# A change to a kernel

A Trainium2 kernel in raw Bass. Each change is traced through the code before it is run; then its result is given, and at the end why.

## The inputs

From the reference program:

~~~python
D_MODEL = 1024
BATCH = 1
SEQ = 256
DEPTH = 2
GRID_W = 64
CTX_LEN = 256
N_EVEN = (DEPTH + 1) // 2
N_ODD = DEPTH // 2
HEAD_DIM = 64
ATTN_HEADS = 8
KV_HEADS = 2
GQA_GROUP = ATTN_HEADS // KV_HEADS
WINDOW = 128
ATTN_BLOCK = 128
ROPE_BASE = 10000.0
GMLP_GROUPS = 8
GMLP_DIM = 64
CHUNK = 128
Q_W = ATTN_HEADS * HEAD_DIM
KV_W = KV_HEADS * HEAD_DIM
A_W = GMLP_GROUPS * GMLP_DIM
IN_W = Q_W + 2 * KV_W + 2 * A_W
MIX_W = Q_W + A_W
POOL_WINDOWS = (2, 4, 8, 16)
POOL_GROUPS = 4
POOL_DIM = D_MODEL // POOL_GROUPS
PEER_HEADS = 8
PEER_NKEYS = 128
PEER_EXPERTS = PEER_NKEYS * PEER_NKEYS
PEER_TOPK = 16
PEER_DKEY = 256
PEER_DHALF = PEER_DKEY // 2
PEER_BLOCK = 128
N_MOD = 6
EPS = 1e-6
DEPTH_2 = 1
NSA_HEADS = 8
NSA_KV_GROUPS = 2
NSA_HEADS_PER_GROUP = NSA_HEADS // NSA_KV_GROUPS
NSA_HEAD_DIM = 64
CMP_BLOCK = 32
CMP_STRIDE = 16
CMP_RATIO = CMP_BLOCK // CMP_STRIDE
CMP_HIDDEN = 256
SLC_BLOCK = 64
SLC_TOPK = 16
WINDOW_2 = 512
Q_BLOCK = 128
GLA_HEADS = 4
GLA_KEY_DIM = 64
def setup_inputs(seed=0):
    out = dict(first_inputs(seed))
    for name, value in second_inputs(seed + 1).items():
        if name != "x":
            out[name + "_2"] = value
    return out
def setup_inputs(seed=0):
    import zlib
    import numpy as np
    out = dict(_drawn_inputs(seed))
    spreads = {}
    factors = {'attn_sink': 8.0,
     'gmlp_b_s': 3.473,
     'pool_scale': 3.291,
     'cmp_pos_k_2': 64.0,
     'cmp_b1_k_2': 64.0,
     'cmp_b2_k_2': 64.0,
     'cmp_pos_v_2': 31.231,
     'cmp_b1_v_2': 28.04,
     'cmp_b2_v_2': 28.212,
     'gla_norm_g_2': 7.335,
     'b_grp_2': 28.96,
     'b_exp_2': 14.339,
     'g_final_2': 8.439,
     'cmp_w1_k_2': 3.696,
     'cmp_w2_k_2': 3.507,
     'g_ffn_2': 4.641}
    for name, (base, spread) in spreads.items():
        noise = np.random.default_rng([zlib.crc32(name.encode()), seed]).standard_normal(out[name].shape)
        drawn = base * np.exp(spread * noise) if base else spread * noise
        out[name] = __import__('jax').numpy.asarray(drawn.astype(out[name].dtype))
    for name, factor in factors.items():
        out[name] = (out[name] * factor).astype(out[name].dtype)
    return out
~~~

## The kernel

This version passes the check below. Parts that the changes do not touch are left out, as marked.

~~~python
from contextlib import ExitStack
import concourse.bass as bass
import numpy as np
from concourse import mybir
F32 = mybir.dt.float32
U32 = mybir.dt.uint32
I32 = mybir.dt.int32
ALU = mybir.AluOpType
ACT = mybir.ActivationFunctionType
AX = mybir.AxisListType.X
P = 128
T = 256
NT = T // P
D = 1024
KT = D // P
# ... lines 16 to 18 left out
RING = 4
# ... lines 20 to 22 left out
HEAD = 16
# ... lines 24 to 37 left out
COL_AT, COL_W = offsets([
    ("c", 8), ("cctx", 8), ("b_a", 2), ("bs", 8), ("posk", 16), ("posv", 16), ("wsT", 1024), ("keysT", 512),
    ("w2k", 128), ("w2v", 128), ("wr", 288), ("wa2", 256)])
ROW_AT, ROW_W = offsets([
# ... lines 42 to 48 left out
FIRST = (0, 2, 1, 3)
# ... lines 50 to 63 left out
    return sum(NT if name in TILED else 1 for name in earlier) + (t if tag in TILED else 0) + 1
def query_no(l, s):
    return 9 * l + s + 2
def normed(tag, n):
    return NT * NORMS.index(tag) + n
def turned(tag, n):
    return 4 * TURNS.index(tag) + n
# ... lines 71 to 85 stand in the diff
    return GROUPS * l + (n - GSLOTS) // PER + 1
# ... lines 87 to 89 left out
def shape_constants():
# ... lines 91 to 108 left out
    row, col = (t // 64).astype(np.float32), (t % 64).astype(np.float32)
# ... lines 110 to 138 left out
def program(nc, a, out):
    ctx = ExitStack()
    with ctx:
# ... lines 142 to 147 left out
        S = Sems()
        const = sb("const", [P, CONST_W])
        cols = sb("cols", [P, COL_W])
        rows = sb("rows", [P, ROW_W])
# ... lines 152 to 155 left out
        hT = sb("hT", [P, KT, T])
# ... lines 157 to 160 left out
        bank = [ctx.enter_context(nc.psum_tensor(f"bank{i}", [P, 512], F32)) for i in range(8)]
# ... lines 162 to 186 left out
        ones = cst("ones")
        band = cst("band").rearrange("p (k g t) -> p k g t", k=NT, g=4)
        wsT = col("wsT").rearrange("p (g q) -> p g q", g=8)
        keysT = col("keysT").rearrange("p (l s n) -> p l s n", l=2, s=2)
        wr = col("wr").rearrange("p (k n) -> p k n", k=KT)
        cv = Carve(0)
# ... lines 193 to 200 stand in the diff
        qk = m1(NT, 640)
# ... lines 202 to 210 left out
        tmp1 = m1(NT * 320)
# ... lines 212 to 222 stand in the diff
        G_arena = pe_(4, 2 * D)
# ... lines 224 to 228 left out
        qb = pe_(4, 4, P)
        gx = qb.rearrange("p a b c -> p (a b c)")[:, 0:D].rearrange("p (a b) -> p a b", a=2)
        s16 = [pe_(16, P), gvec[:, :, :].rearrange("p a b -> p (a b)").rearrange("p (a b) -> p a b", b=P)]
# ... lines 232 to 251 left out
        def dealt(name, c, k=KT):
            chunks = DEALT[name]
            at = k * sum(n for _, n in chunks[:c])
            return a[name][:, at:at + k * chunks[c][1]].rearrange("p (k n) -> p k n", k=k)
        loads, slots, freed, wat = [], [], [], {}
        turn = list(range(RING))
        def enter(load, used, k=None):
            turn.append(turn.pop(0 if k is None else turn.index(k)))
            slots.append(turn[-1])
            loads.append(load)
            freed.append(used)
        def stream(tag, aps, used, places=None):
            wat[tag] = len(loads)
            for c, ap in enumerate(aps):
                enter(ap, used(c), places and places[c])
        lent = {}
        def lend(l):
# ... lines 269 to 271 left out
            for k in lent[l]:
                turn.remove(k)
        def regain(l, at):
            turn[at:at] = lent[l]
# ... lines 276 to 294 stand in the diff
        stream("w1k", [dealt("cmp_w1_k_2", 0, 16)], lambda c: ("hid", 1))
        stream("w1v", [dealt("cmp_w1_v_2", 0, 16)], lambda c: ("hid", 2))
        stream("in2_fill", [dealt("w_in_2", c) for c in Z_ORDER[3:8]], lambda i: ("pin2", 2 * i + 8))
        stream("nsa", [dealt("w_proj_nsa_2", 0, 4)], lambda c: ("branch", 4))
        stream("in2_last", [dealt("w_in_2", c) for c in Z_ORDER[8:10]], lambda i: ("pin2", 2 * i + 18))
# ... lines 300 to 309 stand in the diff
                if i >= first:
                    return wat[tag] + i - first
        def slot(i):
            _, k, n = loads[i].shape
            return ring[:, slots[i], 0:k * n].rearrange("p (k n) -> p k n", k=k)
        w_landed = [S[f"w_landed{i}"] for i in range(RING)]
        def wait_weight(eng, i):
            eng.wait_ge(w_landed[slots[i]], 16 * sum(loads[j] is not None and slots[j] == slots[i] for j in range(i + 1)))
# ... lines 318 to 402 left out
        def flat(ap):
            return ap.rearrange("p a b -> p (a b)")
        block = ctx.enter_context(nc.Block())
        @block.sync
        def _(sp):
# ... lines 408 to 417 stand in the diff
                sp.dma_start(gvec[:, i % 2, :], a["gains"][i:i + 1, :].to_broadcast([P, D])).then_inc(g_landed[i % 2], 16)
            def load_weight(i):
                earlier = [j for j in range(i) if slots[j] == slots[i]]
                if earlier:
                    sem, value = freed[earlier[-1]]
                    sp.wait_ge(S[sem], value)
                sp.dma_start(slot(i), loads[i]).then_inc(w_landed[slots[i]], 16)
            def load_weights(tag, n):
                for i in range(wat[tag], wat[tag] + n):
                    load_weight(i)
# ... lines 428 to 436 left out
            sp.dma_start(ctxn, a["ctx"].rearrange("(t p) d -> p t d", p=P)).then_inc(S["in_ctx"], 16)
            load_weight(wat["in1"])
            load_weight(wat["in1"] + 1)
# ... lines 440 to 484 stand in the diff
            load_weights("in2_fill", 5)
            load_weights("nsa", 1)
# ... lines 487 to 504 left out
        def _(pool):
            for l in range(2):
                for n in range(PICKS * NT):
# ... lines 508 to 512 left out
                    elif n % (2 * HEAD) == 0:
                        pool.wait_ge(S["idx_ready"], 9 * l + n // (2 * HEAD) + 2)
# ... lines 515 to 522 stand in the diff
                        out=gslot(l, n), out_offset=None, in_=a["experts"],
# ... lines 524 to 526 left out
        def _(act_):
# ... lines 528 to 549 left out
            def transposes_out(tag, dst=hT):
                for g in range(4):
# ... lines 552 to 565 stand in the diff
            root_table()
            def first_out(i):
                act_.wait_ge(S["modp"], i + 1)
                act_.activation(mparts[:, i], bank[i % 2][:, :], ACT.Copy).then_inc(S["modp_ev"], 1)
                act_.wait_ge(S["mod"], i + 1)
                c = FIRST[i]
                act_.activation(flat(mod)[:, 512 * c:512 * c + 512], bank[2 + i % 2][:, :], ACT.Copy).then_inc(S["mod_ev"], 1)
# ... lines 573 to 643 left out
            def peer(l):
                tag = f"t2_{l}"
                def enter(t):
                    act_.wait_ge(S["x_mix"], NT * l + t + 1)
                    tile_sum(x, h, t)
                    tile_root(f"n2_{l}", t)
                def turned_out(g):
                    act_.wait_ge(S["turned"], turned(tag, g + 1))
                    act_.activation(hT[:, 4 * (g % 2):4 * (g % 2) + 4, P * (g // 2):P * (g // 2) + P],
                                    bank[g][:, :].rearrange("p (k t) -> p k t", k=4), ACT.Copy).then_inc(S["turned_ev"], 1)
                def query_out(s):
                    act_.wait_ge(S["pq"], query_no(l, s))
                    act_.activation(flat(qb[:, s % 4]), bank[4 + s % 2][:, :], ACT.Copy).then_inc(S["pq_ev"], 1)
                def head_out(hh):
                    act_.wait_ge(S["pq"], 9 * l + hh + 1)
# ... lines 659 to 668 stand in the diff
                def gate_out(m, head=1):
# ... lines 670 to 672 left out
                    act_.activation(part, part, ACT.Exp).then_inc(S["gate_exp"], 1)
# ... lines 674 to 687 stand in the diff
                    act_.wait_ge(S["down_used"], GROUPS * l + j + 1)
# ... lines 689 to 699 left out
                for j in range(GROUPS):
# ... lines 701 to 704 left out
                    if j - 3 in QUERIED:
                        score_out(QUERIED[j - 3])
                    if j == 4:
# ... lines 708 to 718 stand in the diff
                    if l == 0 and (g, i) == (13, 0):
# ... lines 720 to 878 left out
        def _(v):
            link = Chain(v, S["dve_chain"])
            def bc(ap, axis, n):
                ap = ap.unsqueeze(axis)
                shape = list(ap.shape)
                shape[axis] = n
                return ap.to_broadcast(shape)
# ... lines 886 to 906 left out
            def add_tile(t, banks, gain, tag, done):
                for c in range(2):
                    v.wait_ge(S[tag], 2 * t + c + 1)
                    part = x[:, t, 512 * c:512 * c + 512]
                    link(v.tensor_tensor(gt[:, c], bank[banks[c]][:, :], gain[:, 512 * c:512 * c + 512], ALU.mult))
                    ins = v.tensor_tensor(part, part, gt[:, c], ALU.add)
                    if c:
                        ins.then_inc(S[done], 1)
                    else:
                        link(ins)
# ... lines 917 to 951 left out
                v.tensor_copy(both[:, :, k:k + 1], cols[:, 8 * k:8 * k + 8].rearrange("p (a b) -> p a b", b=1)).then_inc(S["cB"], 1)
            v.tensor_copy(cwin[:, :, 31:32], cols[:, 0:8].rearrange("p (a b) -> p a b", b=1)).then_inc(S["cB"], 1)
# ... lines 954 to 960 left out
            for half in range(2):
                v.wait_ge(S["mod_ev"], 2 * half + 2)
                scale = by_half(mod[:, 1], half)
# ... lines 964 to 1064 left out
            def out1(it):
# ... lines 1066 to 1072 left out
                v.tensor_tensor(heads[:, 2 * (it % 2):2 * (it % 2) + 2],
                                bank[6][:, 256 * (it % 2):256 * (it % 2) + 256].rearrange("p (a j d) -> p a j d", a=2, j=2),
                                bc(by_pair_out(ast[:, 5]), 3, 64), ALU.mult).then_inc(S["attn_o"], 1)
            softmax1(0)
            softmax1(1)
# ... lines 1078 to 1091 stand in the diff
            gain_into(mod[:, 4], "norm2_0").then_inc(S["gain_used"], 1)
            v.wait_ge(S["gain_used"], 2)
            def peer(l):
                def start(t):
                    v.wait_ge(S["x_mix"], NT * l + t + 1)
                    tile_mean(f"n2_{l}", t)
# ... lines 1098 to 1111 stand in the diff
                        for hh in range(h0, h1):
                            ins = v.tensor_tensor(cand[:, hh].rearrange("p (a b) -> p a b", a=16),
# ... lines 1114 to 1148 left out
                def down(g):
                    t, hh = g // 8, g % 8
                    for k in range(HEAD):
                        row = gslot(l, HEAD * g + k)[:, 0:D]
# ... lines 1153 to 1171 left out
                            gates(g // 2 + 1)
                def add_experts(t):
                    v.wait_ge(S["up_used"], GROUPS * l + GROUPS // NT * (t + 1))
                    v.wait_ge(S["pq_ev"], query_no(l, 7))
                    for c in range(2):
                        link(v.tensor_tensor(gx[:, c], bank[2 * t + c][:, :], mod[:, 5, 512 * c:512 * c + 512], ALU.mult))
# ... lines 1178 to 1188 stand in the diff
                        tile_mean("n1_1", 0)
                    if l == 0 and g == 14:
                        v.wait_ge(S["mod_ev"], 16 + 6)
                        gain_into(mod[:, 1], "norm1_1").then_inc(S["gain_used"], 1)
                        pool_scale = wait_gain(v, "pool")
                        v.tensor_tensor(mod[:, 2], mod[:, 2], pool_scale, ALU.mult).then_inc(S["gain_used"], 1)
# ... lines 1195 to 1216 left out
# ... lines 1217 to 1223 stand in the diff
                link(v.tensor_scalar(ang[:, i], cst("inv"), posf[:, i:i + 1], None, ALU.mult))
# ... lines 1225 to 1271 left out
            for t in range(NT):
                link(rope2(qr[:, t, 0:512], z[:, t, Z_Q:Z_Q + 512], rtmp[:, 0:256], 4, t))
# ... lines 1274 to 1279 stand in the diff
            b2k = rows[0:64, ROW_AT["b2k"][0]:ROW_AT["b2k"][0] + 64]
            b2v = rows[0:64, ROW_AT["b2v"][0]:ROW_AT["b2v"][0] + 64]
# ... lines 1282 to 1387 left out
            for i, n in enumerate(HALVES):
                b_first, b_later = halves(flat_b, n)
                first, later = halves(decays[i], n)
# ... lines 1391 to 1405 left out
            for i, n in enumerate(HALVES):
                v.wait_ge(S["lev_exp"], i + 1)
                first, later = halves(decays[i], n)
# ... lines 1409 to 1572 left out
        def _(pe):
            def bc(ap, axis, n):
                ap = ap.unsqueeze(axis)
                shape = list(ap.shape)
                shape[axis] = n
                return ap.to_broadcast(shape)
            def accumulate(dst, pairs):
                for i, (lhsT, rhs) in enumerate(pairs):
                    ins = pe.matmul(dst, lhsT, rhs, start=i == 0, stop=i == len(pairs) - 1)
                return ins
            def tile(ap, t):
                return ap[:, P * t:P * t + P]
# ... lines 1585 to 1587 left out
            def transposes(tag, src, ready, per=1):
                for g in range(4):
# ... lines 1590 to 1594 left out
                    for q in range(4):
# ... lines 1596 to 1609 stand in the diff
                    c, t = k // 2, k % 2
                    if k % 2 == 0:
                        wait_weight(pe, first + c)
# ... lines 1613 to 1615 left out
                    accumulate(bank[4 + k % 4][:, 0:widths[c]], [(tile(hT[:, i], t), w[:, i]) for i in range(KT)]).then_inc(
                        S[tag], 1)
            def quartered(dst, column, w):
                for k in range(2):
                    for j in range(4):
# ... lines 1621 to 1639 stand in the diff
                wait_weight(pe, wat["mod0"] + i)
                if i >= 2:
                    pe.wait_ge(S["modp_ev"], i - 1)
                quartered(bank[i % 2], lambda q: both[:, q], slot(wat["mod0"] + i)).then_inc(S["modp"], 1)
            def first_total(i):
                pe.wait_ge(S["modp_ev"], i + 1)
                if i >= 2:
                    pe.wait_ge(S["mod_ev"], i - 1)
                row = 32 * FIRST[i]
# ... lines 1649 to 1651 left out
            def context_total(i):
# ... lines 1653 to 1656 left out
                row = 32 * FIRST[i]
# ... lines 1658 to 1666 left out
            def in_tiles(*tiles):
                for k in tiles:
                    i, n = wat["in1"] + k // 2, INC[k // 2][1]
                    if k % 2 == 0:
                        wait_weight(pe, i)
                    if k == 3:
                        pe.wait_ge(S["pin1_ev"], 1)
                    elif k == 4:
                        pe.wait_ge(S["a_s_ev"], 4)
                    elif k > 4:
                        pe.wait_ge(S["pin1_ev"], k)
                    accumulate(bank[IN_BANK[k]][:, 0:n], [(tile(hT[:, q], k % 2), slot(i)[:, q]) for q in range(KT)]).then_inc(
# ... lines 1679 to 1690 stand in the diff
            first_part(0)
            pe.wait_ge(S["in_modb"], 64)
# ... lines 1693 to 1701 left out
            pe.wait_ge(S["turned_ev"], turned("t1_0", 4))
            in_tiles(0)
# ... lines 1704 to 1709 stand in the diff
            pe.wait_ge(S["rope1"], 2)
# ... lines 1711 to 1715 left out
            pe.wait_ge(S["turned_ev"], turned("tctx", 4))
# ... lines 1717 to 1724 stand in the diff
                pe.transpose(tile(bank[2], t), qk[:, t, 512:640], ident)
# ... lines 1726 to 1753 left out
            def value1(k):
# ... lines 1755 to 1762 left out
                accumulate(bank[6][:, at:at + 64], [(pT[:, k % 2, b], vals[b]) for b in range(4)]).then_inc(S["a_pv"], 1)
# ... lines 1764 to 1770 stand in the diff
                turn1(4 * it)
                if it < 3:
                    scores1(it + 1, 3)
                for p in range(4):
# ... lines 1775 to 1790 stand in the diff
                gmlp_mix(t)
            pe.wait_ge(S["rows_made"], 1)
            pe.wait_ge(S["a_s_ev"], 16)
            pe.wait_ge(S["pin1_ev"], 8)
            for r in range(8):
                if r >= 4:
                    pe.wait_ge(S["mod_ev"], 8 + r - 3)
                pe.matmul(bank[r % 4][:, :], rows_of(r), mrows, start=True, stop=True).then_inc(S["mod"], 1)
            pe.wait_ge(S["mod_ev"], 16)
# ... lines 1800 to 1806 stand in the diff
                    ins = pe.matmul(bank[4 + k // 2][:, 256 * (k % 2):256 * (k % 2) + 256], tile(h[:, t], k), band[:, t, k // 2],
                                    start=t == 0 and k % 2 == 0, stop=t == NT - 1, skip_group_check=True)
                    if t == NT - 1:
                        ins.then_inc(S["operands"], 1)
            def peer(l):
                tag, ready = f"t2_{l}", f"n2_{l}"
                def turn(t):
                    pe.wait_ge(S["normed"], normed(ready, t + 1))
                    for half in range(2):
                        g = 2 * t + half
                        for q in range(4):
# ... lines 1818 to 1836 stand in the diff
                        ins = pe.matmul(tile(bank[6 + s % 2], k), qb[:, s % 4, k], keysT[:, l, k % 2], start=True, stop=True)
                    ins.then_inc(S["ps"], 1)
                def first_query(hh):
                    i = wat[f"wq{l}"]
                    if hh == 0:
                        wait_weight(pe, i)
                        pe.wait_ge(S["turned_ev"], turned(tag, 2))
                    for k in range(2):
                        ins = accumulate(tile(bank[4 + hh], k),
# ... lines 1846 to 1869 stand in the diff
                    if l == 0 and (g, i) == (BLOCKS - 1, 0):
                        pe.wait_ge(S["mod_ev"], 16 + 10)
# ... lines 1872 to 1874 left out
                    for k in range(PER):
                        row = gslot(l, PER * j + k)[:, D:2 * D]
# ... lines 1877 to 1883 left out
                    if j in QUARTERS:
                        quarter(*QUARTERS[j])
                    if (g, i) == (SHADOW, 7):
# ... lines 1887 to 1899 stand in the diff
            pool_bands(1)
            wait_weight(pe, wat["pool"])
# ... lines 1902 to 2101 left out
            for t in range(NT):
                pe.wait_ge(S["AT"], 2 + 2 * len(HALVES))
                for q in range(2):
                    for c in (2 * t, 2 * t + 1):
                        if c:
                            pe.matmul(bank[t][:, 256 * q:256 * q + 256], QZ[:, q, c], st[:, c, q], start=c in (1, 2), stop=False,
                                      skip_group_check=True)
# ... lines 2109 to 2137 left out
            with pe.If(crowded == 0):
# ... lines 2139 to 2153 left out
                def combine(i):
                    pe.wait_ge(S["ysb_made"], 2 * (i + 1))
                    pe.wait_ge(S["selT_made"], i + 1)
                    for t in range(NT):
                        for c in range(2):
                            ins = pe.matmul(bank[4 + 2 * t + c][:, :], selT[:, t], ysb[:, c], start=i == 0, stop=i == PAIRS - 1,
                                            skip_group_check=True)
# ... lines 2161 to 2213 left out
_ROWS = {"sink": "attn_sink", "glag": "gla_norm_g_2", "b1k": "cmp_b1_k_2", "b1v": "cmp_b1_v_2", "b2k": "cmp_b2_k_2",
# ... lines 2215 to 2235 left out
    cols = np.concatenate([part[n] for n in COL_AT], 1)
    row = {n: f[_ROWS[n]].reshape(-1) for n in _ROWS}
    row["brt"] = np.concatenate([f["b_grp_2"][0], f["b_exp_2"][0]])
    rows = np.concatenate([row[n] for n in ROW_AT])[None]
# ... lines 2240 to 2266 left out
~~~

## The check

Each version is built for the chip and then run in the instruction-level simulator with its race detector on. The run must end, and the outputs must be finite and agree with the reference within bounds. A version can fail by a data race, a semaphore race, a deadlock, NaN or inf, wrong values, a read of memory that it has not written, or a refusal by the build. The simulator fills memory that was never written with NaN and refuses most reads of bytes that still belong to an earlier tile.

## Change 1, to the kernel above

~~~diff
--- before.py
+++ after.py
@@ -71,15 +71,14 @@
 OPERANDS = {"tq1": 2, "pctx": 2, "tk1": 1, "ppool": 8, "tkc": 2, "th1": 1, "tq2": 4, "tnsa": 2, "tgla": 3, "tkd": 2, "tgo": 2}
 SHADOW = 4
 STEPS = 15
-HIDDEN = [range(10), range(10, 12)]
-EARLY = 3
-QUARTERS = {3 * (i // 2) + i % 2: (2 + (EARLY + i) // 4, (EARLY + i) % 4) for i in range(24 - EARLY)}
+ROWS = 16
+LATE = [{SHADOW: 8, SHADOW + 1: 9}, {SHADOW: 10, SHADOW + 1: 11}]
+TOTALS = [{SHADOW + 1 + c: c for c in range(10)}, {9: 10, 10: 11}]
+QUERY = [(0, 0), (1, 0), (0, 1), (1, 1), (2, 0), (3, 0), (2, 1), (3, 1)]
+QUARTERS = {3 * (i // 2) + i % 2: (3 + i // 4, i % 4) for i in range(20)}
 QUERIED = {j: s for j, (s, k) in QUARTERS.items() if k == 3}
 def selections(l, m, head=1):
     return 9 * l + (m + 1 if m else head) + 1
-def hidden(l, g):
-    c = HIDDEN[l].start + g - SHADOW
-    return [c] if c in HIDDEN[l] else []
 PER = 2
 GROUPS = PICKS * NT // PER
 def slot_free(l, n):
@@ -193,8 +192,7 @@
         mod = cv(6, D)
         m1 = Carve(cv.at)
         hflat = hT.rearrange("p a b -> p (a b)")
-        cB = hflat[:, 0:256].rearrange("p (a b) -> p a b", a=KT)
-        mpart = hflat[:, 512:1536].rearrange("p (a b) -> p a b", a=2)
+        cwin2 = hflat[:, 0:504].rearrange("p (k n) -> p k n", k=KT)
         proj = m1(NT, 1792)
         mixcat = m1(NT, D)
         mparts = mixcat.rearrange("p a (b n) -> p (a b) n", b=2)
@@ -212,11 +210,11 @@
         gst = m1(5, NT * 8)
         asts = [m1(6, 4) for _ in range(2)]
         modb = arena[:, ARENA - 512:ARENA]
-        modb1 = hflat[:, 1536:2048]
         assert m1.at <= ARENA - 512
         own = cst("band")
         cwin = own[:, 0:504].rearrange("p (k n) -> p k n", k=KT)
         mbias, mrows = own[:, 512:1024], own[:, 1024:1536]
+        mrows1 = rows[:, 8:520]
         both = own[:, 1536:1792].rearrange("p (k n) -> p k n", k=KT)
         pat = cst("pat")
         pe_ = Carve(cv.at)
@@ -276,19 +274,25 @@
         stream("mod0", [dealt("mod_w_0", c) for c in FIRST], lambda i: ("modp", i + 1))
         stream("in1", [dealt("attn_in_w", c) for c in range(4)],
                lambda c: (("pin1", 2), ("operands", operand("pctx", 2)), ("pin1", 6), ("pin1", 8))[c])
-        stream("mod0_rest", [dealt("mod_w_0", c) for c in range(4, 12)], lambda i: ("modp", 4 + i + 1), (0, 1, 0, 1, 0, 2, 1, 3))
-        stream("out1", [dealt("attn_out_w", c) for c in range(2)], lambda c: ("pout1", 3 + c), (0, 2))
-        stream("wq0", [dealt("peer_w_q_0", c) for c in range(3)], lambda c: ("pq", query_no(0, 2 * c + 1)), (1, 3, 0))
+        def mod_row(r):
+            return dealt("mod_w_0", 4 + r) if r < 8 else dealt("mod_w_1", r - 8)
+        def query_used(l):
+            return lambda c: ("pq", query_no(l, QUERY.index((c, 1))))
+        stream("rows", [mod_row(r) for r in range(15)], lambda r: ("modp", 4 + r + 1), (0, 0, 1, 0, 1, 0, 2, 1, 0, 2, 1, 0, 3, 2, 1))
+        stream("out1", [dealt("attn_out_w", c) for c in range(2)], lambda c: ("pout1", 3 + c), (0, 3))
+        stream("wq0", [dealt("peer_w_q_0", 0)], query_used(0), (2,))
+        stream("row_last", [mod_row(15)], lambda r: ("modp", 4 + 15 + 1), (1,))
+        stream("wq0_more", [dealt("peer_w_q_0", c) for c in (1, 2)], lambda i: query_used(0)(i + 1), (1, 0))
+        turn[:] = [3, 2, 1, 0]
         lend(0)
-        stream("wq0_last", [dealt("peer_w_q_0", c) for c in range(3, 4)], lambda c: ("pq", query_no(0, 7)))
-        stream("mod1", [dealt("mod_w_1", c) for c in range(10)], lambda c: ("modp", 12 + c + 1))
-        regain(0, 2)
+        stream("wq0_last", [dealt("peer_w_q_0", 3)], lambda c: query_used(0)(3))
+        stream("late0", [mod_row(8 + c) for c in (8, 9)], lambda i: ("modp", 12 + 8 + i + 1))
+        regain(0, 0)
         stream("pool", [dealt("pool_w", 0)], lambda c: ("py_pool", 4))
-        stream("wq1", [dealt("peer_w_q_1", c) for c in range(3)], lambda c: ("pq", query_no(1, 2 * c + 1)))
+        stream("wq1", [dealt("peer_w_q_1", c) for c in range(3)], query_used(1))
         lend(1)
-        stream("wq1_last", [dealt("peer_w_q_1", c) for c in range(3, 4)], lambda c: ("pq", query_no(1, 7)))
-        stream("mod1_rest", [dealt("mod_w_1", c) for c in range(10, 12)],
-               lambda c: ("modp", 12 + 10 + c + 1))
+        stream("wq1_last", [dealt("peer_w_q_1", 3)], lambda c: query_used(1)(3))
+        stream("late1", [mod_row(8 + c) for c in (10, 11)], lambda i: ("modp", 12 + 10 + i + 1))
         stream("in2", [dealt("w_in_2", c) for c in Z_ORDER[0:2]], lambda i: ("pin2", 2 * i + 2))
         regain(1, 0)
         stream("in2_third", [dealt("w_in_2", c) for c in Z_ORDER[2:3]], lambda i: ("pin2", 2 * i + 6))
@@ -300,10 +304,11 @@
         stream("gla", [dealt("w_proj_gla_2", 0, 4)], lambda c: ("branch", 8))
         stream("out2", [dealt("w_out_2", c) for c in range(2)], lambda c: ("pout2", 2 * c + 2))
         def query_load(l, c):
-            return wat[f"wq{l}"] + c if c < 3 else wat[f"wq{l}_last"]
-        def mod_load(c):
-            first = ("mod1", 0) if c < 10 else ("mod1_rest", 10)
-            return wat[first[0]] + c - first[1]
+            if c == 3:
+                return wat[f"wq{l}_last"]
+            return wat["wq0_more"] + c - 1 if l == 0 and c else wat[f"wq{l}"] + c
+        def row_load(r):
+            return wat["rows"] + r if r < 15 else wat["row_last"]
         def z_load(c):
             i = Z_ORDER.index(c)
             for tag, first in (("in2_last", 8), ("in2_fill", 3), ("in2_third", 2), ("in2", 0)):
@@ -408,10 +413,6 @@
             def load_mod_bias():
                 for c in range(4):
                     sp.dma_start(modb[32 * c:32 * c + 1], a["mod_b"][0:1, 512 * c:512 * c + 512]).then_inc(S["in_modb"], 16)
-            def load_mod1_bias(g):
-                for j in range(4):
-                    c = 4 * g + j
-                    sp.dma_start(modb1[32 * j:32 * j + 1], a["mod_b"][1:2, 512 * c:512 * c + 512]).then_inc(S["in_modb"], 16)
             def load_gain(i):
                 if i >= 2:
                     sp.wait_ge(S["gain_used"], i - 1)
@@ -440,45 +441,38 @@
             band_at = CONST_AT["band"][0]
             sp.dma_start(const[:, 288:band_at], a["const"][:, 288:band_at]).then_inc(S["in_const"], 16)
             sp.wait_ge(S["cB"], 1)
-            sp.dma_start(mbias[0:8], a["mod_b"][0, 2048:6144].rearrange("(r n) -> r n", r=8)).then_inc(S["in_pos"], 16)
+            sp.dma_start(mbias[0:8], a["mod_b"][0, 2048:6144].rearrange("(r n) -> r n", r=8)).then_inc(S["in_mbias"], 16)
+            sp.dma_start(mbias[8:20], a["mod_b"][1, :].rearrange("(r n) -> r n", r=12)).then_inc(S["in_mbias"], 16)
             load_weight(wat["in1"] + 2)
             load_weight(wat["in1"] + 3)
             sp.dma_start(cols[:, 16:COL_W], a["cols"][:, 16:COL_W]).then_inc(S["in_cols"], 16)
-            sp.dma_start(rows[:, :], a["rows"].to_broadcast([P, ROW_W])).then_inc(S["in_rows"], 16)
+            sp.dma_start(rows[:, 0:8], a["rows"][:, 0:8].to_broadcast([P, 8])).then_inc(S["in_rows"], 16)
             sp.dma_start(posi[:, :], a["pos3"]).then_inc(S["in_pos"], 16)
             load_gain(1)
-            load_weights("mod0_rest", 8)
+            load_weights("rows", 15)
             load_weights("out1", 2)
-            load_weights("wq0", 2)
-            sp.wait_ge(S["mod"], 16)
+            load_weights("wq0", 1)
+            load_weights("row_last", 1)
+            load_weights("wq0_more", 2)
+            sp.wait_ge(S["rows_made"], 2)
             sp.dma_start(const[:, band_at:CONST_W], a["const"][:, band_at:CONST_W]).then_inc(S["in_const"], 16)
-            load_weight(wat["wq0"] + 2)
             load_weights("wq0_last", 1)
-            sp.wait_ge(S["pq"], query_no(0, 7))
-            load_mod1_bias(0)
-            load_weights("mod1", 6)
-            sp.wait_ge(S["mod"], 16 + 4)
-            load_mod1_bias(1)
-            for c in range(6, 10):
-                load_weight(mod_load(c))
+            load_weights("late0", 2)
             sp.wait_ge(S["idx_ready"], 9)
             load_gain(2)
             load_gain(3)
-            sp.wait_ge(S["mod"], 16 + 8)
-            load_mod1_bias(2)
             load_gain(4)
             sp.wait_ge(S["up_used"], GROUPS)
             load_weights("pool", 1)
             load_weights("wq1", 3)
             load_weights("wq1_last", 1)
-            sp.wait_ge(S["pq"], query_no(1, 7))
-            load_mod1_bias(2)
-            load_weights("mod1_rest", 2)
+            load_weights("late1", 2)
             sp.wait_ge(S["idx_ready"], 18)
             load_gain(5)
             load_gain(6)
             sp.wait_ge(S["up_used"], 2 * GROUPS)
             load_weights("in2", 2)
+            sp.dma_start(rows[:, 8:ROW_W], a["rows"][:, 8:ROW_W].to_broadcast([P, ROW_W - 8])).then_inc(S["in_rows"], 16)
             load_weights("in2_third", 1)
             load_weights("w1k", 1)
             load_weights("w1v", 1)
@@ -515,8 +509,10 @@
                     if n >= GSLOTS:
                         if n % PER == 0:
                             pool.wait_ge(S["up_used"], slot_free(l, n))
+                    elif n == 4 and l == 0:
+                        pool.wait_ge(S["pout1"], 4)
                     elif n == 6:
-                        pool.wait_ge(S["pq"], query_no(l, 1))
+                        pool.wait_ge(S["pq"], query_no(l, QUERY.index((0, 1))))
                     elif l and n == 0:
                         pool.wait_ge(S["up_used"], GROUPS * l)
                     pool.indirect_dma_start(
@@ -552,14 +548,9 @@
                     act_.wait_ge(S["turned"], turned(tag, g + 1))
                     act_.activation(dst[:, 4 * (g % 2):4 * (g % 2) + 4, P * (g // 2):P * (g // 2) + P],
                                     bank[g][:, :].rearrange("p (k t) -> p k t", k=4), ACT.Copy).then_inc(S["turned_ev"], 1)
-            def mod_part_out(n):
-                act_.wait_ge(S["modp"], 12 + n + 1)
-                if n >= 2:
-                    act_.wait_ge(S["mod"], 16 + n - 1)
-                act_.activation(mpart[:, n % 2], bank[4 + n % 2][:, :], ACT.Copy, scale=1.0 / 32).then_inc(S["modp_ev"], 1)
             def mod_total_out(n):
                 act_.wait_ge(S["mod"], 16 + n + 1)
-                act_.activation(flat(mod)[:, 512 * n:512 * n + 512], bank[6 + n % 2][:, :], ACT.Copy).then_inc(S["mod_ev"], 1)
+                act_.activation(flat(mod)[:, 512 * n:512 * n + 512], bank[6][:, :], ACT.Copy).then_inc(S["mod_ev"], 1)
             act_.wait_ge(S["in_c"], 16)
             act_.activation(cols[:, 0:16], cols[:, 0:16], ACT.Silu).then_inc(S["silu_c"], 1)
             act_.wait_ge(S["in_ident"], 16)
@@ -659,10 +650,11 @@
                     act_.activation(flat(qb[:, 0])[:, 256 * hh:256 * hh + 256], bank[4 + hh][:, 0:256], ACT.Copy).then_inc(
                         S["pq_ev"], 1)
                     act_.wait_ge(S["ps"], 9 * l + hh + 1)
-                    act_.activation(s16[0][:, 2 * hh:2 * hh + 2, :], bank[6 + hh][:, 0:256].rearrange("p (a b) -> p a b", a=2),
+                    act_.activation(s16[0][:, 2 * hh:2 * hh + 2, :],
+                                    bank[6][:, 256 * hh:256 * hh + 256].rearrange("p (a b) -> p a b", a=2),
                                     ACT.Copy).then_inc(S["ps_ev"], 1)
                 def score_out(s):
-                    c, t = s // 2, s % 2
+                    c, t = QUERY[s]
                     act_.wait_ge(S["ps"], query_no(l, s))
                     act_.activation(s16[t][:, 4 * c:4 * c + 4, :], bank[6 + s % 2][:, :].rearrange("p (a b) -> p a b", a=4),
                                     ACT.Copy).then_inc(S["ps_ev"], 1)
@@ -674,14 +666,19 @@
                 enter(0)
                 turned_out(0)
                 turned_out(1)
-                enter(1)
+                if l:
+                    enter(1)
                 head_out(0)
                 head_out(1)
-                turned_out(2)
-                turned_out(3)
                 gate_out(0, 0)
                 query_out(1)
                 score_out(1)
+                if l == 0:
+                    enter(1)
+                turned_out(2)
+                turned_out(3)
+                query_out(2)
+                score_out(2)
                 def weigh(j):
                     t, at = PER * j // PICKS, PER * j % PICKS
                     part = act[:, t, at:at + PER]
@@ -708,11 +705,8 @@
                         gate_out(0)
                     if j == 10 or (j % HEAD == 8 and HEAD < j < 7 * HEAD):
                         gate_out(j // HEAD + 1)
-                    for c in hidden(l, g - 1):
-                        if i == 1:
-                            mod_part_out(c)
-                        if i == 5:
-                            mod_total_out(c)
+                    if i == 5 and g in TOTALS[l]:
+                        mod_total_out(TOTALS[l][g])
                     if l == 0 and (g, i) == (11, 0):
                         act_.wait_ge(S["x_peer"], 1)
                         tile_sum(x, h, 0)
@@ -1078,14 +1072,14 @@
             out1(0)
             softmax1(2)
             out1(1)
+            v.wait_ge(S["in_mbias"], 32)
+            v.wait_ge(S["modp"], 12)
+            v.tensor_tensor(mrows, bank[7][:, :], mbias, ALU.add).then_inc(S["rows_made"], 1)
             softmax1(3)
             gmlp_sums()
             out1(2)
             gmlp_scaled()
             out1(3)
-            v.wait_ge(S["in_pos"], 32)
-            v.wait_ge(S["modp"], 12)
-            v.tensor_tensor(mrows, bank[7][:, :], mbias, ALU.add).then_inc(S["rows_made"], 1)
             gmlp_out()
             v.wait_ge(S["attn_o"], 4)
             v.wait_ge(S["mod_ev"], 16)
@@ -1098,14 +1092,15 @@
                     tile_norm(f"n2_{l}", t, x, h, mod[:, 4], mod[:, 3])
                 add_tile(0, (4, 5) if l == 0 else (0, 1), mod[:, 2], ("pout1", "py_pool")[l], "x_mix")
                 start(0)
-                add_tile(1, (6, 7) if l == 0 else (2, 3), mod[:, 2], ("pout1", "py_pool")[l], "x_mix")
-                start(1)
+                if l:
+                    add_tile(1, (2, 3), mod[:, 2], "py_pool", "x_mix")
+                    start(1)
                 def top_k(m, step, h0=0, h1=2):
                     t, c = m // 4, m % 4
                     sides, picks = range(2 * h0, 2 * h1), slice(16 * h0, 16 * h1)
                     heads = h1 - h0
                     if step == 0:
-                        v.wait_ge(S["ps_ev"], query_no(l, 2 * c + t) if h1 == 2 else 9 * l + 1)
+                        v.wait_ge(S["ps_ev"], query_no(l, QUERY.index((c, t))) if h1 == 2 else 9 * l + 1)
                     if step < 5:
                         top16(step, lambda r: v16[:, r // 2, r % 2], lambda r: i16[:, r], lambda r: s16[t][:, 4 * c + r], sides)
                     elif step == 5:
@@ -1178,11 +1173,20 @@
                     v.tensor_tensor(x[:, t], x[:, t], flat(gx), ALU.add).then_inc(S["x_peer"], 1)
                 for step in range(STEPS):
                     top_k(0, step, 0, 1)
+                if l == 0:
+                    add_tile(1, (2, 3), mod[:, 2], "pout1", "x_mix")
+                    start(1)
+                    v.wait_ge(S["modp"], 4 + ROWS)
+                    v.tensor_tensor(mrows1, bank[7][:, :], mbias, ALU.add).then_inc(S["rows_made"], 1)
                 for g in range(BLOCKS):
                     down(g)
                     if g == SHADOW - 1:
                         v.wait_ge(S["pq"], query_no(l, 7))
-                        v.tensor_copy(cB, bc(cols[:, 0:8], 2, 32)).then_inc(S["cB"], 1)
+                        link(v.memset(cwin2, 0.0))
+                        v.tensor_copy(cwin2[:, :, 31:32], cols[:, 0:8].rearrange("p (a b) -> p a b", b=1)).then_inc(S["cB"], 1)
+                    if g == SHADOW + 3:
+                        v.wait_ge(S["modp"], 4 + 18 + 2 * l)
+                        v.tensor_tensor(mrows1, mrows1, bank[7][:, :], ALU.add).then_inc(S["rows_made"], 1)
                     if g == 9:
                         add_experts(0)
                     if l == 0 and g == 12:
@@ -1217,7 +1221,7 @@
             v.wait_ge(S["normed"], normed("nmix", NT))
             v.tensor_copy(stat[:, 8:9], stat[:, 6:7]).then_inc(S["gain_used"], 1)
             posf = stat[:, 12:15]
-            v.wait_ge(S["in_pos"], 32)
+            v.wait_ge(S["in_pos"], 16)
             link(v.tensor_copy(posf, posi[:, :]))
             ang = tang[:, 0:3]
             for i in range(3):
@@ -1274,6 +1278,7 @@
                 link(rope2(qr[:, t, 512:640], z[:, t, Z_KS:Z_KS + 128], rtmp[:, 256:320], 1, t))
                 rope2(qr[:, t, 640:768], z[:, t, Z_KW:Z_KW + 128], rtmp[:, 320:384], 1, t).then_inc(S["rope2"], 1)
             v.wait_ge(S["hid"], 2)
+            v.wait_ge(S["in_rows"], 32)
             b1 = rows[0:64, ROW_AT["b1k"][0]:ROW_AT["b1k"][0] + 512]
             v.tensor_tensor(flat(H1)[0:64], bank[3][0:64, :], b1, ALU.add).then_inc(S["cmp_v"], 1)
             v.wait_ge(S["cmp"], 2)
@@ -1596,14 +1601,12 @@
                         k = 4 * half + q
                         ins = pe.transpose(bank[g][:, P * q:P * q + P], src[:, t, P * k:P * k + P], ident)
                     ins.then_inc(S["turned"], 1)
-            def project_out1():
-                for t in range(NT):
-                    pe.wait_ge(S["turned_ev"], turned("tcat", 2 * t + 2))
-                    for c in range(2):
-                        i = wat["out1"] + c
-                        wait_weight(pe, i)
-                        accumulate(bank[4 + 2 * t + c][:, :], [(tile(hT[:, q], t), slot(i)[:, q]) for q in range(KT)]).then_inc(
-                            S["pout1"], 1)
+            def project_out1(t, c):
+                pe.wait_ge(S["turned_ev"], turned("tcat", 2 * t + 2))
+                i = wat["out1"] + c
+                wait_weight(pe, i)
+                accumulate(bank[(4, 2)[t] + c][:, :], [(tile(hT[:, q], t), slot(i)[:, q]) for q in range(KT)]).then_inc(
+                    S["pout1"], 1)
             def project(tag, first, widths, ready):
                 pe.wait_ge(S["turned_ev"], turned(ready, 4))
                 for k in range(2 * len(widths)):
@@ -1621,19 +1624,19 @@
                         ins = pe.matmul(dst[32 * j:32 * j + 32, :], column(2 * j + k), w[:, 2 * j + k],
                                         start=k == 0, stop=k == 1, skip_group_check=True)
                 return ins
-            def mod_parts(n):
-                wait_weight(pe, mod_load(n))
-                if n >= 2:
-                    pe.wait_ge(S["modp_ev"], 4 + n - 1)
-                quartered(bank[4 + n % 2], lambda q: cB[:, q], slot(mod_load(n))).then_inc(S["modp"], 1)
+            def late_row(l, c):
+                i, r = wat[f"late{l}"] + c % 2, 8 + c
+                wait_weight(pe, i)
+                for k in range(2):
+                    for j in range(4):
+                        ins = pe.matmul(bank[7][32 * j:32 * j + 32, :], cwin2[:, 2 * j + k, 31 - r:63 - r], slot(i)[:, 2 * j + k],
+                                        start=c % 2 == 0 and k == 0, stop=c % 2 == 1 and k == 1, skip_group_check=True)
+                ins.then_inc(S["modp"], 1)
             def mod_total(n):
-                pe.wait_ge(S["modp_ev"], 4 + n + 1)
-                if n >= 2:
-                    pe.wait_ge(S["mod_ev"], 16 + n - 1)
-                row = 32 * (n % 4)
-                pe.matmul(bank[6 + n % 2][:, :], ones, mpart[:, n % 2], start=True, stop=False)
-                pe.matmul(bank[6 + n % 2][:, :], ones[row:row + 1], modb1[row:row + 1], start=False, stop=True).then_inc(
-                    S["mod"], 1)
+                pe.wait_ge(S["rows_made"], 2 if n < 8 else 3 if n < 10 else 4)
+                if n:
+                    pe.wait_ge(S["mod_ev"], 16 + n)
+                pe.matmul(bank[6][:, :], rows_of(8 + n), mrows1, start=True, stop=True).then_inc(S["mod"], 1)
             def rows_of(r):
                 return pat[:, r:r + 1].to_broadcast([P, P])
             def first_part(i):
@@ -1679,12 +1682,14 @@
                         S["pin1"], 1)
             def row_parts(*rows):
                 for r in rows:
-                    i = wat["mod0_rest"] + r
+                    i = row_load(r)
+                    if r == 8:
+                        pe.wait_ge(S["rows_made"], 1)
                     wait_weight(pe, i)
                     for k in range(2):
                         for j in range(4):
                             ins = pe.matmul(bank[7][32 * j:32 * j + 32, :], cwin[:, 2 * j + k, 31 - r:63 - r], slot(i)[:, 2 * j + k],
-                                            start=r == 0 and k == 0, stop=r == 7 and k == 1, skip_group_check=True)
+                                            start=r == 0 and k == 0, stop=r in (7, ROWS - 1) and k == 1, skip_group_check=True)
                     ins.then_inc(S["modp"], 1)
             pe.wait_ge(S["in_ident"], 16)
             pe.wait_ge(S["cB"], 3)
@@ -1704,6 +1709,8 @@
             for i in range(4):
                 context_total(i)
             in_tiles(1, 2, 3)
+            pe.wait_ge(S["cB"], 4)
+            row_parts(0)
             pe.wait_ge(S["mod_ev"], 8)
             pe.wait_ge(S["modp_ev"], 4)
             transposes("tctx", ctxn, "nctx")
@@ -1717,8 +1724,7 @@
             for t in range(NT):
                 accumulate(bank[t][:, 0:256], [(tile(hcT[:, i], t), slot(wat["in1"] + 1)[:, i, 0:256]) for i in range(KT)]).then_inc(
                     S["operands"], 1)
-            pe.wait_ge(S["cB"], 4)
-            row_parts(0)
+            row_parts(1)
             pe.wait_ge(S["rope1"], 4)
             pe.wait_ge(S["operands_ev"], operand("pctx", NT))
             for t in range(NT):
@@ -1764,7 +1770,8 @@
             pe.wait_ge(S["operands_ev"], operand("tk1", 1))
             scores1(0, 0, 1, 2, 3)
             in_tiles(4)
-            row_parts(1)
+            row_parts(2, 3)
+            between = {(1, 1): 6, (1, 3): 7, (2, 1): 10, (2, 3): 11, (3, 1): 13, (3, 3): 14}
             for it in range(4):
                 if it < 3:
                     scores1(it + 1, 0, 1, 2)
@@ -1775,16 +1782,18 @@
                     if p < 3:
                         turn1(4 * it + p + 1)
                     value1(4 * it + p)
-                    if it == 3 and p < 3:
-                        row_parts(5 + p)
+                    if (it, p) in between:
+                        row_parts(between[it, p])
                 if it == 0:
                     in_tiles(5)
-                    row_parts(2)
+                    row_parts(4, 5)
                 elif it == 1:
-                    in_tiles(6, 7)
-                    row_parts(3)
+                    in_tiles(6)
+                    row_parts(8)
+                    in_tiles(7)
+                    row_parts(9)
                 elif it == 2:
-                    row_parts(4)
+                    row_parts(12)
             pe.wait_ge(S["in_cols"], 16)
             pe.wait_ge(S["a_pt_ev"], 16)
             for t in range(NT):
@@ -1800,7 +1809,9 @@
             pe.wait_ge(S["mixed"], NT)
             transposes("tcat", mixcat, "attn_o", per=2)
             pe.wait_ge(S["attn_o"], 4)
-            project_out1()
+            project_out1(0, 0)
+            project_out1(0, 1)
+            project_out1(1, 0)
             def pool_bands(t):
                 pe.wait_ge(S["normed"], normed("n1_1", t + 1))
                 for k in range(8):
@@ -1818,19 +1829,20 @@
                             ins = pe.transpose(tile(bank[g], q), tile(h[:, t], 4 * half + q), ident)
                         ins.then_inc(S["turned"], 1)
                 def quarter(s, k):
-                    c, t = s // 2, s % 2
+                    c, t = QUERY[s]
                     i = query_load(l, c)
                     if k == 0:
                         if t == 0:
                             wait_weight(pe, i)
-                        if c == 0:
-                            pe.wait_ge(S["turned_ev"], turned(tag, 2 * t + 2))
+                        else:
+                            pe.wait_ge(S["turned_ev"], turned(tag, 4))
                         pe.wait_ge(S["pq_ev"], query_no(l, max(s - 2, 0)))
                     ins = accumulate(tile(bank[4 + s % 2], k), [(tile(slot(i)[:, q], k), tile(hT[:, q], t)) for q in range(KT)])
                     if k == 3:
                         ins.then_inc(S["pq"], 1)
                 def scores(s):
-                    t = s % 2
+                    if l == 0 and s == 1:
+                        pe.wait_ge(S["rows_made"], 2)
                     pe.wait_ge(S["pq_ev"], query_no(l, s))
                     pe.wait_ge(S["ps_ev"], query_no(l, max(s - 2, 0)))
                     for k in range(4):
@@ -1846,24 +1858,26 @@
                                          [(tile(slot(i)[:, q], 2 * hh + k), tile(hT[:, q], 0)) for q in range(KT)])
                     ins.then_inc(S["pq"], 1)
                 def first_scores(hh):
-                    if l == 0:
-                        pe.wait_ge(S["x_mix"], NT)
                     pe.wait_ge(S["pq_ev"], 9 * l + hh + 1)
                     for k in range(2):
-                        ins = pe.matmul(tile(bank[6 + hh], k), qb[:, 0, 2 * hh + k], keysT[:, l, k], start=True, stop=True)
+                        ins = pe.matmul(tile(bank[6], 2 * hh + k), qb[:, 0, 2 * hh + k], keysT[:, l, k], start=True, stop=True)
                     ins.then_inc(S["ps"], 1)
                 turn(0)
                 first_query(0)
                 first_scores(0)
+                if l == 0:
+                    row_parts(15)
                 first_query(1)
                 first_scores(1)
-                turn(1)
+                if l == 0:
+                    project_out1(1, 1)
                 for k in range(4):
                     quarter(1, k)
-                for k in range(EARLY):
+                turn(1)
+                scores(1)
+                for k in range(4):
                     quarter(2, k)
-                    if k == 0:
-                        scores(1)
+                scores(2)
                 for j in range(GROUPS):
                     g, i = j // 8, j % 8
                     t = g // 8
@@ -1887,13 +1901,10 @@
                         pe.wait_ge(S["cB"], 5 + l)
                         pe.wait_ge(S["pq_ev"], query_no(l, 7))
                         pe.wait_ge(S["ps_ev"], query_no(l, 7))
-                    if i == 7:
-                        for c in hidden(l, g):
-                            mod_parts(c)
-                    if i == 3:
-                        for c in hidden(l, g - 1):
-                            pe.wait_ge(S["in_modb"], 64 * (2 + c // 4 + l))
-                            mod_total(c)
+                    if i == 7 and g in LATE[l]:
+                        late_row(l, LATE[l][g])
+                    if i == 3 and g in TOTALS[l]:
+                        mod_total(TOTALS[l][g])
             peer(0)
             pe.wait_ge(S["x_peer"], 1)
             keep_warm(8, 0)
~~~

### Trace

1. The diff, hunk by hunk.
- Constants: `ROWS`, `LATE`, `TOTALS` and `QUERY` replace `HIDDEN` and `EARLY`; `QUARTERS` starts at query 3.
- Buffers: `cwin2` in `hflat[:, 0:504]` replaces `cB` and `mpart`. `mrows1 = rows[:, 8:520]` is new and `modb1` is gone.
- Streams: `rows` (15), `row_last`, `wq0_more`, `late0`, `late1`, with new ring places.
- SP: `mbias` rows 0 to 19 on `in_mbias`, `rows` split in two, const band load gated by `rows_made` 2.
- Pool: new wait at `n == 4`.
- ACT: totals all from bank 6; both first heads in bank 6; `enter(1)` moved later.
- Vector: first `mrows` earlier, `add_tile(1)` of layer 0 after the first `top_k`, and two kinds of write to `mrows1`.
- PE: `project_out1(t, c)` in banks 4, 5, 2, 3; rows 0 to 15 in bank 7; `late_row`; `mod_total` from `mrows1`.

2. Do the ring places deadlock? `in1` occupies slots 0 to 3. Row places are 0,0,1,0,1,0,2,1,0,2,1,0,3,2,1. Row 0 waits `pin1` 2 and row 1 waits `modp` 5. Row 6 (slot 2) waits `pin1` 6, given by `in_tiles(5)` before PE needs row 6 at (1,1). Row 12 (slot 3) waits `pin1` 8, from `in_tiles(7)`; rows 9, 10 and 11 load ahead of it. Row 13 waits `modp` 14 (row 9), row 14 waits `modp` 15. PE issues 0,1,2,3,4,5,6,7,8,9,10,11,12,13,14,15, so `modp` 4+r+1 matches. `out1` takes slots 0 and 3 after `modp` 16 and 17. `wq0[0]` takes slot 2 after 18, `row_last` slot 1 after 19, `wq0_more` slot 1 after 20 and slot 0 after `pout1` 3. No cycle appears.

3. Does `rows_made` 1 at row 8 lock up? Vector gives it after `out1(1)`, on `modp` 12 and `in_mbias` 32. Row 7 at (1,3) gives `modp` 12, and the values of `it == 1` precede row 8 in PE order. It closes.

4. Is the const band overwritten too soon? SP now waits `rows_made` 2 instead of `mod` 16. Vector gives that after `modp` 20, which is PE row 15, behind the eight `mrows` matmuls. The Trainium skill's TensorE page says matmuls start and complete in program order, so those reads are finished. `cwin`, `mbias` and `mrows` are dead by then.

5. Banks. `project_out1(1, c)` writes banks 2 and 3 after `turned("tcat", 4)` has been evacuated. `turn(1)` reuses 2 and 3 behind `normed("n2_0", 2)`, which follows `add_tile(1, (2, 3), ...)`. `first_scores(1)` shares bank 6 with head 0: it waits `pq_ev` 9l+2, set by an ACT copy queued after head 0's bank 6 read. ACT is strict FIFO, so they are ordered. `scores(1)` writes bank 7 behind `rows_made` 2 in layer 0. These close.

6. Does `pat` reach column 19, as `rows_of(8 + n)` needs? Its width is in omitted lines, so this stays open and carries no finding. `cwin2` slices are in range: r = 16 gives 15:47 and r = 19 gives 12:44, within 63.

7. The late rows of layer 0. PE: `if i == 7 and g in LATE[l]` issues rows 16 and 17 at g = 4 and 5, giving `modp` 21 and 22. Vector, after `down(7)`:
`v.wait_ge(S["modp"], 4 + 18 + 2 * l)`
`v.tensor_tensor(mrows1, mrows1, bank[7][:, :], ALU.add)`.
The wait value is 22, so bank 7 is complete. This rewrites all 128 partitions and 512 columns of `mrows1` in place.

8. Who reads `mrows1` around that write? `TOTALS[0]` is {5:0, 6:1, 7:2, 8:3, ..., 14:9}. PE at i == 3 runs `pe.matmul(bank[6][:, :], rows_of(8 + n), mrows1, ...)`. For n < 8 its waits are `rows_made` 2 and `mod_ev` 16+n. Is `mod_total(1)` at g = 6 ordered before the vector write? That write only waits for `modp` 22, from g = 5, i = 7, before `mod_total(1)` in PE order. No `mod` or `mod_ev` wait stands before it. Might other waits in vector `down` order it? `down` for blocks up to 7 has omitted lines, so n = 1 is not settled by itself.

9. Take n = 2 at PE g = 7, i = 3, and n = 3 at g = 8. PE's g = 7 groups depend on block 7's dot products from vector `down(7)`, so n = 2 runs at about the time vector has finished `down(7)` and starts the `mrows1` add. The add need not follow n = 2: its own wait is `modp` 22, and the picks that `down(7)` takes need at most `up_used` 60, which PE gives just before `mod_total(2)`. Nor is n = 2 required to follow the add, since it asks for `rows_made` 2 and the add gives 3. The first read that waits for 3 is n = 8. A matmul read and a Vector write of the same SBUF bytes are therefore unordered. Numerically the other rows receive zero from bank 7 (`cwin2` is zero outside column 31), but the overlap is still a race that the detector sees.

10. `mod[:, 5]` in layer 1. `TOTALS[1]` is {9: 10, 10: 11}, and ACT writes `flat(mod)[:, 5120:6144]` at g = 9 and 10, i = 5. Vector at g == 9 calls `add_experts(0)`, which reads `mod[:, 5, ...]` after only `up_used` 128+64 and `pq_ev`. In the old code those totals came at g = 5 and 6, ahead of the PE work of g = 7 that `up_used` 192 covers. Now `up_used` 192 covers nothing of g = 9. The first half is unordered against ACT's write. The second half needs block 10, whose `down(10)` follows `add_experts(0)`, so it is read stale from layer 0. This is a second fault, giving a race and wrong values.

11. Remaining places. The late `rows[:, 8:ROW_W]` DMA follows `up_used` 2·GROUPS, behind PE's g = 10 read in layer 1. The ring under picks 4 and 6 is covered by `pout1` 4 and query index 2, if the omitted `lend` takes the first two of [3, 2, 1, 0]. `pool_bands` follows `mod_ev` 26. These hold on the printed lines.

12. Ranking: the in-place `mrows1` update against `mod_total(2)` and its neighbours comes first, in layer 0, and rests on missing waits whatever the timing. The unguarded `mod[:, 5]` read in layer 1 comes later and would also give wrong values. The forecast is a data race on `mrows1`.

Verdict before the run: it fails with a data race (chance of passing: 6 in 100).

### Result

The version deadlocked.

~~~text
DeadlockException: Deadlock detected!
simulate(): machine quiescent with 44 timeline(s) still parked — deadlock:
  core 0 I-124: parked on SemWait { wait: SyncWait { sync_type: semaphore, id: 123, ant_name: Some("rows_made"), wait_mode: sem_ge_imm, wait_value: Some(2), wait_reg: None }, receive_overhead_ns: 0 }
  core 0 I-2396: parked on SemWait { wait: SyncWait { sync_type: semaphore, id: 166, ant_name: Some("ps"), wait_mode: sem_ge_imm, wait_value: Some(3), wait_reg: None }, receive_overhead_ns: 8 }
  core 0 I-410: parked on SemWait { wait: SyncWait { sync_type: semaphore, id: 124, ant_name: Some("pq"), wait_mode: sem_ge_imm, wait_value: Some(4), wait_reg: None }, receive_overhead_ns: 8 }
  core 0 I-5721: parked on SemWait { wait: SyncWait { sync_type: semaphore, id: 150, ant_name: Some("norm_sum"), wait_mode: sem_ge_imm, wait_value: Some(6), wait_reg: None }, receive_overhead_ns: 7 }
[cut]
~~~

## Trying a fix

No step of the trace found this. In the printed part of the message, which is cut, `ps` 3 is ACT's `score_out(1)` and `norm_sum` 6 is likely Vector's `start(1)` of layer 0. ACT issues `enter(1)` only after `score_out(1)`. Vector cannot pass `start(1)` without that sum, so `normed` for `turn(1)` and `rows_made` 2 never come. PE needs both before `scores(1)`, which gives `ps` 3: a cycle. SP at `rows_made` 2 and Pool at `pq` 4 only follow it. The change's moved `enter(1)` closes the ring. With PE's and Vector's orders kept, it has to stand before `score_out(1)`; moving PE's `turn(1)` alone leaves the `rows_made` edge. Steps 8 to 10 name two faults behind it: `mod_total(2)` against the `mrows1` add needs `mod` 19, and layer 1's `mod[:, 5]` needs earlier totals and `mod_ev` 28.

~~~diff
--- before.py
+++ after.py
@@ -74,5 +74,5 @@
 ROWS = 16
 LATE = [{SHADOW: 8, SHADOW + 1: 9}, {SHADOW: 10, SHADOW + 1: 11}]
-TOTALS = [{SHADOW + 1 + c: c for c in range(10)}, {9: 10, 10: 11}]
+TOTALS = [{SHADOW + 1 + c: c for c in range(10)}, {8: 10, 9: 11}]
 QUERY = [(0, 0), (1, 0), (0, 1), (1, 1), (2, 0), (3, 0), (2, 1), (3, 1)]
 QUARTERS = {3 * (i // 2) + i % 2: (3 + i // 4, i % 4) for i in range(20)}
@@ -673,7 +673,7 @@
                 gate_out(0, 0)
                 query_out(1)
-                score_out(1)
                 if l == 0:
                     enter(1)
+                score_out(1)
                 turned_out(2)
                 turned_out(3)
@@ -1169,4 +1169,5 @@
                     v.wait_ge(S["up_used"], GROUPS * l + GROUPS // NT * (t + 1))
                     v.wait_ge(S["pq_ev"], query_no(l, 7))
+                    v.wait_ge(S["mod_ev"], 16 + 12 * l)
                     for c in range(2):
                         link(v.tensor_tensor(gx[:, c], bank[2 * t + c][:, :], mod[:, 5, 512 * c:512 * c + 512], ALU.mult))
@@ -1187,4 +1188,5 @@
                     if g == SHADOW + 3:
                         v.wait_ge(S["modp"], 4 + 18 + 2 * l)
+                        v.wait_ge(S["mod"], 16 + 3)
                         v.tensor_tensor(mrows1, mrows1, bank[7][:, :], ALU.add).then_inc(S["rows_made"], 1)
                     if g == 9:
~~~

ACT's `enter(1)` now needs `x_mix` 2, behind `pout1` 4, which PE gives before `quarter(1)`. The new waits should not lock: `mod` 19 comes from block 7 after `down(7)`, and `mod_ev` 28 from block 9 after `down(9)`, with `rows_made` 4 given after `down(7)`. Left open are the width of `pat`, other readers of `rows`, and what the layer 0 `add_tile(1)` scratch shares with `top_k`. A pass is somewhat more likely than not. Chance of passing: 66 in 100.

The patched version passed the check.

The run confirms that the hang is gone; the patched version was not run on a chip. The bodies of `tile_sum` and `tile_mean`, through which `enter(1)` feeds `start(1)`, are in left-out lines; that edge is read from the names and from `norm_sum` 6 in the message. Moving `enter(1)` cures the fault and keeps the change's later `add_tile(1, ...)`. The `mod` 19 wait makes the `mrows1` add wait for `mod_total(2)`, which gives up that overlap. In layer 0 the `mod_ev` wait for 16 is already met. The race waits and `TOTALS[1]` were not tested alone, so their need is unproven.

## Why change 1 failed

Each engine's stream meets its waits in order, so an instruction placed behind a wait cannot help to satisfy it. The rule comes from the code: ACT's `enter(1)` may not stand behind a score that PE issues only after the second tile's norm.

Before the change ACT ran `enter(1)` ahead of `head_out(0)`, and Vector ran `start(1)` ahead of the first `top_k`, so that norm depended on no score. `scores(1)` had no `rows_made` wait either. A chip would hang too (not run); the Trainium skill's page on hangs lists unsatisfiable semaphore waits as a cause.

The trace in hindsight. Step 5 went wrong. It took "`scores(1)` writes bank 7 behind `rows_made` 2 in layer 0" as closing a bank reuse, and did not ask whether that wait could be met. Step 2 looked for cycles in the ring loads and step 3 only at `rows_made` 1. The moved `enter(1)` was listed in step 1 and not traced further. Writing the three orders side by side would have shown the ring: ACT `score_out(1)` then `enter(1)`; PE `turn(1)` then `scores(1)`; Vector `start(1)` then the `rows_made` increment.

Steps 7 to 9 found missing order on `mrows1`, though not the first failure, and no run shows that race. Step 9 also counts n = 3 as unordered without showing it: its block follows Vector's `down(8)`, which likely orders it after the add. Step 10's unguarded `mod[:, 5]` read is guarded in the patched version by `mod_ev` 28. With `TOTALS[1]` unchanged that wait could not be met, because total 11 at g = 10 needs `down(10)`, so the patched version moves the totals to g = 8 and 9. Step 12 forecast a data race as the first failure, which was wrong; it did not list the hang, which needs no special timing.

To carry over. When a change delays one stage on several engines (here the second tile's norm) and reorders their streams, list each engine's new order of waits and increments side by side and look for a ring. A wait that protects a bank must also be shown to be reachable.
